# A change to a kernel

A Trainium2 kernel in raw Bass. Each change is traced through the code before it is run; then its result is given, and at the end why.

## The inputs

From the reference program:

~~~python
D_MODEL = 1024
BATCH = 1
SEQ = 256
DEPTH = 2
N_MIXERS = 2
DIFF_HEAD_DIM = 64
DIFF_HEADS = D_MODEL // (2 * DIFF_HEAD_DIM)
MOBA_HEAD_DIM = 64
MOBA_HEADS = D_MODEL // MOBA_HEAD_DIM
MOBA_BLOCK = 256
MOBA_TOPK = 3
Q_BLOCK = 128
MOBA_Q_CHUNK = 16
D_FF = 2816
N_EXPERTS = 8
TOP_K_EXPERTS = 2
D_EXPERT = 3584
NORM_EPS = 1e-6
SUBLN_EPS = 1e-5
N_DIFF_LAYERS = (DEPTH + 1) // 2
N_MOBA_LAYERS = DEPTH // 2
kernel_name = 'hybrid_diffattn_moba_moe_trunk'
_drawn_inputs = setup_inputs
def setup_inputs(seed: int = 0) -> dict:
    key = jax.random.key(seed)
    ks = jax.random.split(key, 18)
    D = D_MODEL
    nrm = jax.random.normal
    return {
        'x': nrm(ks[0], (BATCH, SEQ, D), jnp.float32),
        'norm_mix': 1.0 + 0.02 * nrm(ks[1], (DEPTH, D), jnp.float32),
        'norm_ffn': 1.0 + 0.02 * nrm(ks[2], (DEPTH, D), jnp.float32),
        'diff_w_qkv': nrm(ks[3], (N_DIFF_LAYERS, D, 3 * D), jnp.float32) * D ** -0.5,
        'diff_w_o': nrm(ks[4], (N_DIFF_LAYERS, D, D), jnp.float32) * D ** -0.5,
        'diff_lambda': 0.1 * nrm(ks[5], (N_DIFF_LAYERS, 4, DIFF_HEAD_DIM), jnp.float32),
        'diff_subln': 1.0 + 0.02 * nrm(ks[6], (N_DIFF_LAYERS, 2 * DIFF_HEAD_DIM), jnp.float32),
        'moba_w_qkv': nrm(ks[7], (N_MOBA_LAYERS, D, 3 * D), jnp.float32) * D ** -0.5,
        'moba_w_o': nrm(ks[8], (N_MOBA_LAYERS, D, D), jnp.float32) * D ** -0.5,
        'ffn_w_gate': nrm(ks[9], (N_DIFF_LAYERS, D, D_FF), jnp.float32) * D ** -0.5,
        'ffn_w_up': nrm(ks[10], (N_DIFF_LAYERS, D, D_FF), jnp.float32) * D ** -0.5,
        'ffn_w_down': nrm(ks[11], (N_DIFF_LAYERS, D_FF, D), jnp.float32) * D_FF ** -0.5,
        'moe_router': nrm(ks[12], (N_MOBA_LAYERS, D, N_EXPERTS), jnp.float32) * D ** -0.5,
        'moe_w_gate': nrm(ks[13], (N_MOBA_LAYERS, N_EXPERTS, D, D_EXPERT), jnp.float32) * D ** -0.5,
        'moe_w_up': nrm(ks[14], (N_MOBA_LAYERS, N_EXPERTS, D, D_EXPERT), jnp.float32) * D ** -0.5,
        'moe_w_down': nrm(ks[15], (N_MOBA_LAYERS, N_EXPERTS, D_EXPERT, D), jnp.float32) * D_EXPERT ** -0.5,
        'final_norm': 1.0 + 0.02 * nrm(ks[16], (D,), jnp.float32),
    }
def setup_inputs(seed=0):
    import zlib
    import numpy as np
    out = dict(_drawn_inputs(seed))
    spreads = {}
    factors = {}
    for name, (base, spread) in spreads.items():
        noise = np.random.default_rng([zlib.crc32(name.encode()), seed]).standard_normal(out[name].shape)
        drawn = base * np.exp(spread * noise) if base else spread * noise
        out[name] = __import__('jax').numpy.asarray(drawn.astype(out[name].dtype))
    for name, factor in factors.items():
        out[name] = (out[name] * factor).astype(out[name].dtype)
    return out
~~~

## The kernel

This version passes the check below. Parts that the changes do not touch are left out, as marked.

~~~python
import math
from contextlib import ExitStack
import numpy as np
import concourse.bass as bass
from concourse import mybir
F32 = mybir.dt.float32
F32R = mybir.dt.float32r
I32 = mybir.dt.int32
U32 = mybir.dt.uint32
ALU = mybir.AluOpType
ACT = mybir.ActivationFunctionType
AX = mybir.AxisListType
P = 128
GROUP = 512
RING = 7
HL = 12
AHEAD = 8
# ... lines 18 to 20 left out
def trunk(nc, x, norm_mix, norm_ffn, diff_w_qkv, diff_w_o, diff_lambda, diff_subln, moba_w_qkv, moba_w_o,
          ffn_w_gate, ffn_w_up, ffn_w_down, moe_router, moe_w_gate, moe_w_up, moe_w_down, final_norm, out):
    _, T, D = x.shape
    TB = T // P
    KD = D // P
    FF = ffn_w_gate.shape[2]
    E, DE = moe_w_gate.shape[1], moe_w_gate.shape[3]
    W = 512
    NF = -(-FF // W)
# ... lines 30 to 44 left out
    QKV = [("qk", 0), ("v", 0), ("qk", 1), ("qk", 2), ("v", 1), ("qk", 3)]
# ... lines 46 to 68 left out
    NS = len(slots)
# ... lines 70 to 72 left out
    NG = first_group[NS]
# ... lines 74 to 99 left out
    MAX_ITEMS = E + 3
# ... lines 101 to 104 left out
    with ExitStack() as ctx:
        def sb(name, shape, dt=F32, stack=ctx):
            return stack.enter_context(nc.sbuf_tensor(name, shape, dt))
        def sem(name):
            return ctx.enter_context(nc.semaphore(name))
        raw = ExitStack()
        ring = [sb(f"ring{r}", [P, SLOT], F32, raw) for r in range(RING)]
        raw.close()
        wlo = [sb(f"wlo{r}", [P, SLOT], F32R) for r in range(RING)]
        whi = sb("whi", [P, HL, GROUP], F32R)
        items = ExitStack()
        slot_rows = sb("slot_rows", [P, D], F32, items)
        y_rows = sb("y_rows", [P, D], F32, items)
        items.close()
        xhi = sb("xhi", [P, KD, T], F32R)
        xlo = sb("xlo", [P, KD, T], F32R)
        resT = sb("resT", [P, KD, T])
        rowbuf = sb("rowbuf", [P, TB, D])
        rt = sb("rt", [P, KD, E])
        expert_no = sb("expert_no", [P, E])
        ident = sb("ident", [P, P])
        ones = sb("ones", [P, P])
        before = sb("before", [P, P])
        slotno = sb("slotno", [P, P])
        gain_rows = sb("gain_rows", [40, P])
        gain_cols = sb("gain_cols", [P, 40])
        small = sb("small", [P, 16])
        ssq = sb("ssq", [P, 2, TB])
        rstd = sb("rstd", [P, 2, TB])
# ... lines 134 to 165 left out
        ihi = sb("ihi", [P, KD, P], F32R)
        ilo = sb("ilo", [P, KD, P], F32R)
        yhi = sb("yhi", [P, D], F32R)
# ... lines 169 to 174 left out
        rt_parts = sb("rt_parts", [P, KD, 2 * E], F32R)
# ... lines 176 to 179 left out
        logitT = sb("logitT", [2 * E, T])
        count = pickT[:, :].rearrange("p (a t) -> p a t", a=2)
        chosen = sb("chosen", [P, 2, TB, E])
        member = sb("member", [P, TB, E], F32R)
        pos = sb("pos", [P, 3, E])
        over = sb("over", [P, 5 + E])
        over2 = sb("over2", [P, 2 + E])
        over4 = sb("over4", [P, 4 + E])
        over_before = sb("over_before", [P, E])
        far = sb("far", [P, TB, E])
        jump = sb("jump", [P, E])
        key_jump = sb("key_jump", [P, 2, TB])
        jump_base = sb("jump_base", [P, E])
        first_place = sb("first_place", [P, E])
        place = sb("place", [P, TB, E])
        taken = sb("taken", [P, 2, TB, E])
        hit = sb("hit", [P, 3, E])
        key = sb("key", [P, 2, TB])
        pairs = sb("pairs", [P, 2, TB, 2])
        row_of = sb("row_of", [P, 2, TB], U32)
# ... lines 200 to 204 left out
        extra_f = sb("extra_f", [P, 4])
        extra = sb("extra", [P, 4], I32)
        psA = ctx.enter_context(nc.psum_tensor("psA", [P, 2, W], F32))
        psB = ctx.enter_context(nc.psum_tensor("psB", [P, 2, W], F32))
        psY = ctx.enter_context(nc.psum_tensor("psY", [P, 4, W], F32))
        x_rows = nc.dram_tensor("x_rows", [T + 1, D], F32, kind="Internal").ap()
        out_rows_of = nc.dram_tensor("out_rows_of", [(MAX_ITEMS + 1) * P, D], F32, kind="Internal").ap()
# ... lines 212 to 221 left out
        group_used = sem("group_used")
# ... lines 223 to 231 left out
        sq_done = sem("sq_done")
        sq_added = sem("sq_added")
        norm_mm = sem("norm_mm")
        norm_eps = sem("norm_eps")
        norm_set = sem("norm_set")
# ... lines 237 to 268 left out
        block_done = sem("block_done")
        block_added = sem("block_added")
        thi_done = sem("thi_done")
        tlo_done = sem("tlo_done")
        rowT_mm = sem("rowT_mm")
        rows_set = sem("rows_set")
        logit_mm = sem("logit_mm")
        logitT_out = sem("logitT_out")
        count_set = sem("count_set")
        rowhi_done = sem("rowhi_done")
        rowlo_done = sem("rowlo_done")
# ... lines 280 to 285 left out
        place_set = sem("place_set")
        pos_set = sem("pos_set")
        table_set = sem("table_set")
        pick_set = sem("pick_set")
        gather_mm = sem("gather_mm")
# ... lines 291 to 297 stand in the diff
        table_in = sem("table_in")
        token_set = sem("token_set")
        slot_rows_in = sem("slot_rows_in")
        gate_set = sem("gate_set")
        y_out = sem("y_out")
        y_stored = sem("y_stored")
# ... lines 304 to 315 left out
        stored = sem("stored")
        block = ctx.enter_context(nc.Block())
        def repeat(ap, dim, n):
            layout = [list(d) for d in ap.ap]
# ... lines 320 to 325 stand in the diff
            return t[:, :, :].rearrange("p b n -> p (b n)")[:, 0:w * TB]
        def hid_parts(c):
            if c % 2 == 0:
                return hhi, hlo
            return [t[:, :, :].rearrange("p (b a) n -> p b (a n)", a=2) for t in (ihi, ilo)]
        def blocks(t, first, n):
            return t[:, first:first + n, :].rearrange("p k t -> p (k t)")
        def T_part(which, first, n):
            return blocks(hid_parts(first // 4)[which], first % 4, n)
        def f(ap):
            return ap.bitcast(F32)
# ... lines 337 to 363 left out
        def out_row(tb):
            return blocks(resT, tb * KD // TB, KD // TB)
        def n_items(eng):
            eng.wait_ge(table_set, 1)
            return eng.value_load(extra[0:1, 0:1], min_val=0, max_val=3) + E
        def slot_landed(i, j):
            last = max(s for s in range(NS) if s % RING == (NS + j) % RING)
# ... lines 371 to 375 left out
        GAIN_ROW = (0, 2 * KD, KD, 3 * KD)
        NORM_OF = {0: 0, 2: 1, 3: 2}
        ADDED = {2: 0, 3: 4}
        PARTS = [(half, tb) for half in range(2) for tb in range(TB)]
        def turned(b, q):
            if b == 0:
                return psY[:, q, :]
            return psA[:, q, :] if q < 2 else psY[:, q - 2, :]
        def raw_block(b, q):
            return psY[:, q, :] if b == 0 else blocks(resT, 2 * q, 2)
        def four(ps):
            return ps[:, :, :].rearrange("p b (a t) -> p (b a) t", t=T)
        def half_of(t, half):
            return t[:, :, half * W:(half + 1) * W]
# ... lines 390 to 395 stand in the diff
                sp.dma_start(rowbuf[:, tb, :], x[0, tb * P:(tb + 1) * P, :]).then_inc(x_in[tb], 16)
            for s, (src, groups) in enumerate(slots):
                if s == 2:
                    sp.dma_start(lam, diff_lambda[0].partition_broadcast(P)).then_inc(lam_in, 16)
                    sp.dma_start(rt[:, :, :], moe_router[0].rearrange("(k p) e -> p k e", p=P)).then_inc(router_in, 16)
                if s >= RING:
                    sp.wait_ge(group_used, first_group[s - RING + 1])
                dst = ring[s % RING][:, 0:groups * GROUP]
                if s in paired:
                    dst = dst.rearrange("p (k a n) -> p k a n", a=2, n=T)
                    first = 0
                    if s == 0:
                        for j in range(3):
                            ks = slice(2 * j, 2 * j + 2)
                            for a in range(2):
                                sp.dma_start(dst[:, ks, a, :], src[:, ks, a, :]).then_inc(head_in[j], 16)
                        first = 6
                    for a in range(2):
                        sp.dma_start(dst[:, first:, a, :], src[:, first:, a, :]).then_inc(slot_full[s % RING], 16)
                else:
                    dst = dst.rearrange("p (k n) -> p k n", n=src.shape[2])
                    sp.dma_start(dst, src).then_inc(slot_full[s % RING], 16)
            used_past = sp.alloc_register("used_past")
            sp.reg_mov(used_past, NG + GS * (1 - RING))
            def load(r, dst, src):
                sp.wait_ge(group_used, used_past)
                sp.dma_start(dst, src).then_inc(slot_full[r], 16)
                sp.reg_add(used_past, used_past, GS)
            def item(i, e):
                for j, (kind, c) in enumerate(item_slots):
                    r = (NS + j) % RING
                    if kind == "down":
                        src = moe_w_down[0][e, c * W:(c + 1) * W, :].rearrange("(g p) n -> p g n", p=P)
                    else:
                        w = moe_w_gate if kind == "gate" else moe_w_up
                        src = w[0][e, :, c * W:(c + 1) * W].rearrange("(k p) n -> p k n", p=P)
                    load(r, ring[r][:, :].rearrange("p (k n) -> p k n", n=src.shape[2]), src)
                    if j == RING:
                        sp.wait_ge(y_out, i + 1)
                        sp.dma_start(out_rows_of[bass.ds(i * P, P), :], y_rows[:, :]).then_inc(y_stored, 16)
            with sp.Fori(0, E) as i:
# ... lines 437 to 442 stand in the diff
            r = NS % RING
            load(r, ring[r][:, :].rearrange("p (k n) -> p k n", n=W), cols(moe_w_gate[0], KD, 0, W))
            for tb in range(TB):
                sp.wait_ge(out_rows, tb + 1)
                sp.dma_start(out[0, tb * P:(tb + 1) * P, :], out_row(tb)).then_inc(stored, 16)
            sp.wait_ge(stored, 16 * TB)
        @block.scalar
        def _(act):
            split = [0]
            def split_to(n):
                n = min(-(-n // lo_piece(n)) * lo_piece(n), NG)
                while split[0] < n:
                    m, size = split[0], hi_piece(split[0])
                    s, g = group_of[m]
                    if s == 0 and g < 6:
                        act.wait_ge(head_in[g // 2], 32)
                    elif s == 0 or g == 0:
                        act.wait_ge(slot_full[s % RING], full_at[s])
                    if m >= HL:
                        act.wait_ge(group_used, m + size - HL)
                    nc.scalar.copy(hi_of(m, size), part_of(ring, s, g, size)).then_inc(hi_done, size)
                    split[0] += size
            def squares(b, q):
# ... lines 466 to 469 left out
                if q >= 2:
                    act.wait_ge(sq_added, 4 * NORM_OF[b] + q - 1)
                nc.scalar.activation(sq_next if q else sq_first, blocks(resT, 2 * q, 2), ACT.Square,
                                     scale=D ** -0.5).then_inc(sq_done, 1)
            def normed_hi(b, q):
# ... lines 475 to 478 left out
                for a in range(2):
                    col = GAIN_ROW[NORM_OF[b]] + 2 * q + a
                    ins = nc.scalar.activation(xhi[:, 2 * q + a, :], raw_block(b, q)[:, a * T:(a + 1) * T], ACT.Copy,
                                               scale=gain_cols[:, col:col + 1])
                ins.then_inc(xhi_done, 1)
            def heads_hi(b, first, last):
                for q in range(first, last):
                    bank = turned(b, q)
                    act.wait_ge(turn_done, TURNS[b] + q + 1)
                    if b == 1:
                        ins = nc.scalar.activation(blocks(xhi, 2 * q, 2), bank, ACT.Copy,
                                                   scale=gain_cols[:, 4 * KD:4 * KD + 1])
# ... lines 491 to 493 left out
            def exps(layer, u):
                n = UNITS * layer + u
                keys = (u % TB + 1) * P
                for i in range(2):
                    act.wait_ge(min_done, 2 * n + i + 1)
                    ins = nc.scalar.activation(probs[:, u % 2, i, 0:keys], psY[:, i, 0:keys], ACT.Exp,
                                               scale=-1.0, bias=score_min[:, layer, u, i:i + 1],
                                               accum_out=prob_sum[:, layer, u, i:i + 1])
                ins.then_inc(exp_done, 1)
            def copy_probT(layer, u):
                n = UNITS * layer + u
                blocks = (u % TB + 1) * (1 if layer == 0 else 2)
# ... lines 506 to 524 left out
            def copy_values(layer, idx):
# ... lines 526 to 529 left out
                for tb in range(TB):
                    ins = nc.scalar.activation(val[:, tb, half * W:(half + 1) * W], ps[:, tb, :], ACT.Copy,
                                               scale=rstd_all[:, T + tb:T + tb + 1])
# ... lines 533 to 543 left out
            for layer in range(2):
# ... lines 545 to 596 left out
                for c in range(NF):
# ... lines 598 to 601 left out
                    last = down_slot[c - 1] if 0 < c < NF - 1 else up_slot[c]
# ... lines 603 to 606 left out
                    nc.scalar.copy(flat(hid_parts(c)[0], w), flat(hidT, w)).then_inc(hhi_done, 1)
# ... lines 608 to 615 left out
            nc.scalar.copy(rt_parts[:, :, 0:E], rt[:, :, :]).then_inc(rt_split, 1)
            nc.scalar.copy(ident_r[:, :], ident[:, :])
            nc.scalar.copy(count[:, 0, :], ones[:, :])
            nc.scalar.copy(count[:, 1, :], before[:, :]).then_inc(count_set, 1)
            def item_split(i, first, last):
                for m in range(first, last, 2):
                    j, g = m // GS, m % GS
                    if g == 0:
                        act.wait_ge(slot_full[(NS + j) % RING], slot_landed(i, j))
# ... lines 625 to 634 stand in the diff
                act.wait_ge(m_hidT, i * NE + (c + 1))
# ... lines 636 to 684 stand in the diff
                act.wait_ge(gate_set, i + 1)
                act.wait_ge(y_stored, 16 * (i + 1))
                act.wait_ge(group_used, used_at(i, 0))
                nc.scalar.activation(y_rows[:, :], psY[:, 0:2, :].rearrange("p b n -> p (b n)"), ACT.Copy,
                                     scale=gate_of_slot[:, 0:1]).then_inc(y_out, 1)
                done = AHEAD
                for c in range(NE):
                    stop = GS * (item_slot["gate", c] + 1) + AHEAD
                    item_split(i, done, stop)
                    done = stop
                    if c:
                        hidden_hi(i, c - 1)
                    act.wait_ge(group_used, used_at(i, stop - AHEAD))
                    nc.scalar.activation(hid, psA[:, 0, :], ACT.Silu).then_inc(m_silu, 1)
# ... lines 699 to 707 left out
            for half in range(2):
                act.wait_ge(group_used, used_at(n, 4 * half - 4))
                nc.scalar.activation(yhi[:, half * W:(half + 1) * W], psY[:, half, :], ACT.Copy,
                                     scale=gate_of_slot[:, 0:1]).then_inc(yhi_done, 1)
# ... lines 712 to 718 left out
        def _(pool):
            links = [0]
            def link(ins):
                links[0] += 1
                ins.then_inc(chain_pool, 1)
                pool.wait_ge(chain_pool, links[0])
# ... lines 725 to 751 left out
            def root(norm, at):
                pool.wait_ge(norm_eps, norm + 1)
                nc.gpsimd.tensor_tensor(at, at, halfneg[:, 0:TB], ALU.pow).then_inc(norm_set, 1)
# ... lines 755 to 769 left out
            nc.gpsimd.memset(f(yhi[:, :]), 0.0).then_inc(zero_set, 1)
            pool.wait_ge(zero_set, 1)
            pool.dma_start(x_rows[T:T + 1, :], f(yhi[0:1, :])).then_inc(scratch_set, 16)
            pool.dma_start(table_of.rearrange("(p b) c -> p (b c)", p=P),
                           table[:, :, :].rearrange("p b c -> p (b c)")).then_inc(scratch_set, 16)
# ... lines 775 to 777 left out
            nc.gpsimd.tensor_scalar(first_place[:, :], expert_no[:, :], float(P), None, ALU.mult)
            nc.gpsimd.tensor_scalar(jump_base[:, :], expert_no[:, :], -float(P), float(P * (E - 1)), ALU.mult,
                                    ALU.add).then_inc(scales_set, 1)
            root(3, rstd[:, 0, :])
            tt = nc.gpsimd.tensor_tensor
            pool.wait_ge(pos_set, 1)
            link(nc.gpsimd.tensor_scalar(over[:, 5:5 + E], pos[:, 2, :], float(P), None, ALU.is_gt))
# ... lines 785 to 791 stand in the diff
            link(tt(hit[:, :, :], hit[:, :, :], repeat(over[:, 5:5 + E], 1, 3), ALU.mult))
            link(tt(hit[:, :, :], hit[:, :, :], repeat(expert_no[:, :], 1, 3), ALU.mult))
# ... lines 794 to 808 stand in the diff
                                                 pairs[:, a, tb, :], None).then_inc(pairs_out, 16)
            pool.wait_ge(pairs_out, 16 * 4)
            pool.dma_start(table[:, :, :], table_of.rearrange("(b p) c -> p b c", p=P)).then_inc(table_in, 16)
            pool.wait_ge(table_in, 16)
            n = n_items(pool)
            with pool.Fori(0, n) as i:
                pool.wait_ge(y_out, i + 1)
                nc.gpsimd.tensor_copy(gate_of_slot[:, :], table[:, bass.ds(i + 1, 1), 1]).then_inc(gate_set, 1)
                pool.wait_ge(gather_mm, 2 * i + 2)
                nc.gpsimd.tensor_copy(token_of[:, :], table[:, bass.ds(i + 2, 1), 0]).then_inc(token_set, 1)
                pool.wait_ge(table_in, 16)
                pool.wait_ge(token_set, i + 1)
                nc.gpsimd.indirect_dma_start(slot_rows[:, :], None, x_rows[:, :],
                                             bass.IndirectOffsetOnAxis(token_of[:, 0:1], 0)).then_inc(slot_rows_in, 16)
            nc.gpsimd.tensor_copy(last_token[:, 0:1], table[:, bass.ds(n, 1), 0])
            link(nc.gpsimd.tensor_copy(last_token[:, 1:2], table[:, bass.ds(n, 1), 0]))
            pool.wait_ge(y_stored, 16 * (n + 1))
# ... lines 826 to 829 left out
            for a in range(2):
                if a:
                    pool.wait_ge(back_in, 16 * TB)
                for tb in range(TB):
                    nc.gpsimd.indirect_dma_start(rowbuf[:, tb, :], None, out_rows_of[:, :],
                                                 bass.IndirectOffsetOnAxis(row_of[:, a, tb:tb + 1], 0),
                                                 compute_op=ALU.add).then_inc(back_in, 16)
# ... lines 837 to 844 left out
        def _(dve):
            links = [0]
            def link(ins):
                links[0] += 1
                ins.then_inc(chain_dve, 1)
                dve.wait_ge(chain_dve, links[0])
# ... lines 851 to 860 left out
            def normed_lo(b, q):
                dve.wait_ge(xhi_done, 4 * b + q + 1)
                for a in range(2):
                    k, col = 2 * q + a, GAIN_ROW[NORM_OF[b]] + 2 * q + a
# ... lines 865 to 868 left out
            def heads_lo(b, first, last):
                for q in range(first, last):
                    bank = turned(b, q)
# ... lines 872 to 879 left out
            def add_block(bank, q, signal, n=1):
                r = blocks(resT, 2 * q, 2)
                nc.vector.tensor_tensor(r, bank, r, ALU.add).then_inc(signal, n)
            def add_squares(norm, q, part):
                dve.wait_ge(sq_done, 4 * norm + q + 1)
                if q >= 2:
                    dve.wait_ge(sq_added, 4 * norm + q - 1)
                nc.vector.tensor_tensor(sq_first, sq_first, part, ALU.add).then_inc(sq_added, 1)
# ... lines 888 to 892 left out
            def norm_column(norm):
                dve.wait_ge(norm_mm, norm + 1)
                if norm < 3:
                    dst, src = rstd_all[:, T:T + TB], psY[:, 3, T:T + TB]
# ... lines 897 to 978 left out
            for layer in range(2):
# ... lines 980 to 1060 left out
                for c in range(NF):
# ... lines 1062 to 1077 left out
                    last = down_slot[c - 1] if 0 < c < NF - 1 else up_slot[c]
# ... lines 1079 to 1091 left out
            def item_halve(i, first, last, step=4):
                for m in range(first, last, step):
                    j, g = m // GS, m % GS
                    dve.wait_ge(hi_done, used_at(i, m + step))
                    nc.vector.tensor_tensor(item_part(wlo, j, g, step), item_part(ring, j, g, step),
                                            f(hi_of(NG + m, step)), ALU.subtract).then_inc(lo_done, step)
            def raw_lo(first, n):
                dve.wait_ge(thi_done, first + n)
                nc.vector.tensor_tensor(T_part(1, first, n), blocks(resT, first, n), f(T_part(0, first, n)),
                                        ALU.subtract).then_inc(tlo_done, n)
            def rows_lo(half):
                dve.wait_ge(rowhi_done, half + 1)
                for tb in range(TB):
                    ins = nc.vector.scalar_tensor_tensor(
                        out=half_rows(xlo, half)[:, tb, :], in0=rowbuf[:, tb, half * W:(half + 1) * W],
                        scalar=rstd[:, 0, tb:tb + 1], in1=f(half_rows(xhi, half)[:, tb, :]), op0=ALU.mult, op1=ALU.subtract)
                ins.then_inc(rowlo_done, 1)
            halve_to(NG)
# ... lines 1110 to 1133 stand in the diff
            dve.wait_ge(logit_half, 1)
            link(nc.vector.tensor_tensor(logit[:, :, :], pair[:, :, 1, :], logit[:, :, :], ALU.add))
            for tb in range(TB):
                ins = nc.vector.max(top[:, tb, :], logit[:, tb, :])
# ... lines 1138 to 1144 left out
            nc.vector.tensor_tensor(member[:, :, :], chosen[:, 0, :, :], chosen[:, 1, :, :], ALU.add).then_inc(member_set, 1)
# ... lines 1146 to 1148 left out
            nc.vector.tensor_tensor(place[:, :, :], psA[:, 0, 0:TB * E].rearrange("p (b e) -> p b e", e=E),
                                    repeat(first_place[:, :], 1, TB), ALU.add).then_inc(place_set, 1)
            dve.wait_ge(place_set, 1)
            link(nc.vector.tensor_tensor(taken[:, :, :, :], chosen[:, :, :, :], repeat(place[:, :, :], 1, 2), ALU.mult))
            link(nc.vector.tensor_reduce(out=key[:, :, :], in_=taken[:, :, :, :], axis=AX.X, op=ALU.add))
            def first_one_hots():
                for tb in range(TB):
                    ins = nc.vector.tensor_scalar(eqA[:, tb, :], slotno[:, :], key[:, 0, tb:tb + 1], None, ALU.is_equal)
                ins.then_inc(pick_set, 1)
            def one_hots():
                dve.wait_ge(pick_set, 1)
                for tb in range(TB):
                    ins = nc.vector.scalar_tensor_tensor(
                        out=pick[:, tb, :], in0=slotno[:, :], scalar=key[:, 1, tb:tb + 1], in1=eqA[:, tb, :],
# ... lines 1163 to 1173 stand in the diff
                nc.vector.tensor_tensor(hlo[:, :, place_of(c)], psB[:, 1, :].rearrange("p (b t) -> p b t", t=P),
                                        f(hhi[:, :, place_of(c)]), ALU.subtract).then_inc(m_hlo, 1)
            first_one_hots()
# ... lines 1177 to 1201 stand in the diff
                done = AHEAD
                for c in range(NE):
                    stop = GS * (item_slot["gate", c] + 1) + AHEAD
                    item_halve(i, done, stop)
                    if c:
                        hidden_lo(i, c - 1)
                    done, stop = stop, GS * (item_slot["up", c] + 1) + AHEAD
# ... lines 1209 to 1211 left out
                    dve.wait_ge(group_used, used_at(i, stop - AHEAD))
                    nc.vector.tensor_tensor(hid, psB[:, 0, :], hid, ALU.mult).then_inc(m_hid, 1)
# ... lines 1214 to 1221 left out
            for half in range(2):
                ws = slice(half * W, (half + 1) * W)
                dve.wait_ge(yhi_done, half + 1)
                nc.vector.scalar_tensor_tensor(out=ylo[:, ws], in0=psY[:, half, :], scalar=gate_of_slot[:, 0:1],
                                               in1=f(yhi[:, ws]), op0=ALU.mult, op1=ALU.subtract).then_inc(ylo_done, 1)
            dve.wait_ge(back_in, 16 * 2 * TB)
            for part, (half, tb) in enumerate(PARTS):
                dve.wait_ge(scatter_mm, part + 1)
                ps, r = psA[:, half, :] if tb else psY[:, 2 + half, :], rowbuf[:, tb, half * W:(half + 1) * W]
                nc.vector.tensor_tensor(r, ps, r, ALU.add).then_inc(add_done, 1)
# ... lines 1232 to 1237 left out
        def _(pe):
            mm = nc.tensor.matmul
# ... lines 1240 to 1290 left out
            def qkv_group(layer, idx, g):
                kind, j = QKV[idx]
                if g == 0 and idx >= 2:
                    last, at = QKV[idx - 2]
# ... lines 1295 to 1362 left out
            def weigh_values(layer, u):
# ... lines 1364 to 1369 left out
                wide = P // heads
                for i in range(heads):
                    for kb in range(tb + 1):
                        c = pair * P + i * wide
# ... lines 1374 to 1382 stand in the diff
            nc.tensor.transpose(psA[:, 0, 0:4 * KD + 1], gain_rows[0:4 * KD + 1, :],
                                ident[0:4 * KD + 1, 0:4 * KD + 1]).then_inc(gains_T, 1)
            pe.wait_ge(consts, 1)
            for tb in range(TB):
                pe.wait_ge(x_in[tb], 16)
                for k in range(KD):
                    ins = nc.tensor.transpose(psY[:, k // 2, k % 2 * T + tb * P:k % 2 * T + (tb + 1) * P],
# ... lines 1390 to 1457 left out
            ins.then_inc(block_done, 1)
            for fb in range(4):
                for n in (end - 5, end - 2, end - 1):
                    ins = last_block(n, fb, n == end - 1)
                if fb == 1:
                    ins.then_inc(block_done, 1)
                if fb == 3:
                    ins.then_inc(group_used, 5)
            def turn_rows(half, tb):
                for k in range(4 * half, 4 * half + 4):
# ... lines 1468 to 1495 stand in the diff
            mm(psA[:, 0, E:2 * E], count[:, 1, :], member[:, 1, :], start=True, stop=False)
# ... lines 1497 to 1509 stand in the diff
                if part:
                    ins.then_inc(gather_mm, 1)
            def turn_slots(i, q):
                pe.wait_ge(slot_rows_in, 16 * i)
                for k in range(4 * q, 4 * q + 4):
                    ins = nc.tensor.transpose(psY[:, 2 + q, (k % 4) * P:(k % 4 + 1) * P], slot_rows[:, k * P:(k + 1) * P],
                                              ident[:, :])
                ins.then_inc(gather_mm, 1)
# ... lines 1518 to 1522 left out
            def item_slot_products(i, j):
# ... lines 1524 to 1530 left out
                for g in range(GS):
# ... lines 1532 to 1540 left out
                    if j == 0:
                        pe.wait_ge(ilo_done, KD * i + (g + 1))
                    if kind == "down":
                        half, k = divmod(g, FBW) if j == IS - 1 else (g % 2, g // 2)
                        ins = three(psY[:, half, :], hhi[:, k, place_of(c)], hlo[:, k, place_of(c)], wh, wl,
                                    c == 0 and k == 0, c == NE - 1 and k == FBW - 1)
                    else:
# ... lines 1548 to 1561 stand in the diff
                    item_slot_products(i, j)
                    if kind == "gate" and c:
                        hidden_turn(i, c - 1)
            pe.wait_ge(ilo_done, KD * n + KD)
# ... lines 1566 to 1587 left out
~~~

## The check

Each version is built for the chip and then run in the instruction-level simulator with its race detector on. The run must end, and the outputs must be finite and agree with the reference within bounds. A version can fail by a data race, a semaphore race, a deadlock, NaN or inf, wrong values, a read of memory that it has not written, or a refusal by the build. The simulator fills memory that was never written with NaN and refuses most reads of bytes that still belong to an earlier tile.

## Change 1, to the kernel above

~~~diff
--- before.py
+++ after.py
@@ -291,7 +291,6 @@
         ihi_done = sem("ihi_done")
         ilo_done = sem("ilo_done")
         zero_set = sem("zero_set")
-        xn_set = sem("xn_set")
         scratch_set = sem("scratch_set")
         pairs_set = sem("pairs_set")
         pairs_out = sem("pairs_out")
@@ -320,6 +319,8 @@
             return bass.AP(ap.tensor, ap.offset, layout[:dim] + [[0, n]] + layout[dim:])
         def half_rows(t, half):
             return t[:, :, :].rearrange("p k t -> p (k t)").rearrange("p (b h n) -> p b h n", b=TB, n=W)[:, :, half, :]
+        def row_parts(t, tb):
+            return t[:, :, :].rearrange("p k t -> p (k t)")[:, tb * D:(tb + 1) * D]
         def place_of(c):
             return slice(c % 2 * P, c % 2 * P + P)
         def flat(t, w):
@@ -390,6 +391,10 @@
         def half_of_bank(half):
             return psY[:, 2 * half:2 * half + 2, :]
         sq_first, sq_next = blocks(hidT, 0, 2), blocks(hidT, 2, 2)
+        raw_sq = (sq_first, sq_next, rowbuf[:, 1, 0:W], rowbuf[:, 1, W:D])
+        SUMMED = 4 * 3 + 2
+        def slot_bank(i, q):
+            return psY[:, q, :] if i is None else psY[:, 2 + q, :]
         @block.sync
         def _(sp):
             for tb in range(TB):
@@ -437,6 +442,7 @@
                 item(i, i)
             n = n_items(sp)
             with sp.If(n > E):
+                sp.wait_ge(table_set, 2)
                 with sp.Fori(E, n) as i:
                     e = sp.value_load(extra[0:1, bass.ds(i - (E - 1), 1)], min_val=0, max_val=E - 1)
                     item(i, e)
@@ -625,10 +631,10 @@
                     act.wait_ge(group_used, used_at(i, m + 2 - HL))
                     nc.scalar.copy(hi_of(NG + m, 2), item_part(ring, j, g, 2)).then_inc(hi_done, 2)
             def gather_hi(i, q):
-                act.wait_ge(gather_mm, 2 * i + (q + 1))
+                act.wait_ge(gather_mm, q + 1 if i is None else 2 * i + (q + 1))
                 for a in range(4):
                     col = GAIN_ROW[3] + 4 * q + a
-                    ins = nc.scalar.activation(ihi[:, 4 * q + a, :], psY[:, 2 + q, a * P:(a + 1) * P], ACT.Copy,
+                    ins = nc.scalar.activation(ihi[:, 4 * q + a, :], slot_bank(i, q)[:, a * P:(a + 1) * P], ACT.Copy,
                                                scale=gain_cols[:, col:col + 1])
                 ins.then_inc(ihi_done, 1)
             def hidden_hi(i, c):
@@ -636,49 +642,49 @@
                 nc.scalar.copy(hhi[:, :, place_of(c)], psB[:, 1, :].rearrange("p (b t) -> p b t", t=P)).then_inc(m_hhi, 1)
             def raw_hi(first, n):
                 nc.scalar.copy(T_part(0, first, n), blocks(resT, first, n)).then_inc(thi_done, n)
-            def raw_square(dst, first):
-                nc.scalar.activation(dst, blocks(resT, first, 2), ACT.Square, scale=D ** -0.5).then_inc(sq_done, 1)
-            split_to(NG)
-            item_split(0, 0, AHEAD // 2)
-            for q in range(2):
-                act.wait_ge(block_added, 2 * q + 2)
-                raw_hi(2 * q, 2)
-            for q in range(2):
-                raw_square(sq_next if q else sq_first, 2 * q)
-            act.wait_ge(zero_set, 1)
-            act.dma_start(out_rows_of[E * P:(MAX_ITEMS + 1) * P, :].rearrange("(b p) n -> p b n", p=P),
-                          repeat(f(yhi[:, :]), 1, MAX_ITEMS + 1 - E)).then_inc(y_stored, 16)
-            act.wait_ge(block_added, 6)
-            raw_hi(4, 2)
-            act.wait_ge(sq_added, 4 * 3 + 1)
-            raw_square(sq_next, 4)
-            for k in range(6, KD):
-                act.wait_ge(block_added, k + 1)
-                raw_hi(k, 1)
-            raw_square(rowbuf[:, 1, W:D], 6)
-            act.wait_ge(logit_mm, 1)
-            nc.scalar.copy(logitT[:, :], psA[0:2 * E, 0, 0:T]).then_inc(logitT_out, 1)
-            for half in range(2):
+            def raw_square(q):
+                nc.scalar.activation(raw_sq[q], blocks(resT, 2 * q, 2), ACT.Square, scale=D ** -0.5).then_inc(sq_done, 1)
+            def rows_out(half):
                 act.wait_ge(rowT_mm, 2 * half + 2)
-                if half == 1:
-                    act.wait_ge(sq_added, 4 * 3 + 3)
                 nc.scalar.copy(half_of(rowbuf, half), half_of_bank(half)).then_inc(rows_set, 1)
-                if half == 0:
-                    item_split(0, AHEAD // 2, AHEAD - 2)
-            act.wait_ge(place_set, 1)
-            nc.scalar.copy(pos[:, :, :], psA[:, 0, 0:3 * E].rearrange("p (b e) -> p b e", e=E)).then_inc(pos_set, 1)
-            act.wait_ge(norm_set, 4)
-            for half in range(2):
+            def rows_hi(half):
                 act.wait_ge(rows_set, half + 1)
                 for tb in range(TB):
                     ins = nc.scalar.activation(half_rows(xhi, half)[:, tb, :], rowbuf[:, tb, half * W:(half + 1) * W],
                                                ACT.Copy, scale=rstd[:, 0, tb:tb + 1])
                 ins.then_inc(rowhi_done, 1)
+            split_to(NG)
+            item_split(0, 0, AHEAD - 2)
+            for q in range(2):
+                act.wait_ge(block_added, 2 * q + 2)
+                raw_hi(2 * q, 2)
+            raw_square(0)
+            act.wait_ge(block_added, 6)
+            raw_hi(4, 2)
+            raw_square(1)
+            raw_square(2)
+            for k in range(6, KD):
+                act.wait_ge(block_added, k + 1)
+                raw_hi(k, 1)
+            raw_square(3)
+            act.wait_ge(logit_mm, 1)
+            nc.scalar.copy(logitT[:, :], psA[0:2 * E, 0, 0:T]).then_inc(logitT_out, 1)
+            act.wait_ge(sq_added, SUMMED)
+            rows_out(0)
+            act.wait_ge(zero_set, 1)
+            act.dma_start(out_rows_of[E * P:(MAX_ITEMS + 1) * P, :].rearrange("(b p) n -> p b n", p=P),
+                          repeat(f(yhi[:, :]), 1, MAX_ITEMS + 1 - E)).then_inc(y_stored, 16)
+            act.wait_ge(norm_set, 4)
+            rows_hi(0)
+            act.wait_ge(place_set, 1)
+            nc.scalar.copy(pos[:, :, :], psA[:, 0, 0:3 * E].rearrange("p (b e) -> p b e", e=E)).then_inc(pos_set, 1)
+            rows_out(1)
+            rows_hi(1)
             act.wait_ge(wdiff, 1)
             nc.scalar.activation(wtmp[:, 0, :], wtmp[:, 1, :], ACT.Exp).then_inc(wexp, 1)
             nc.scalar.activation(small[:, 8:9], ones[:, 0:1], ACT.Silu)
             for q in range(2):
-                gather_hi(0, q)
+                gather_hi(None, q)
             n = n_items(act)
             with act.Fori(0, n) as i:
                 item_split(i, AHEAD - 2, AHEAD)
@@ -785,7 +791,11 @@
             link(tt(over2[:, 2:2 + E], over[:, 4:4 + E], over[:, 3:3 + E], ALU.add))
             link(tt(over4[:, 4:4 + E], over2[:, 2:2 + E], over2[:, 0:E], ALU.add))
             link(tt(over_before[:, :], over4[:, 4:4 + E], over4[:, 0:E], ALU.add))
-            tt(extra_f[:, 0:1], over_before[:, E - 1:E], over[:, 4 + E:5 + E], ALU.add)
+            link(tt(extra_f[:, 0:1], over_before[:, E - 1:E], over[:, 4 + E:5 + E], ALU.add))
+            nc.gpsimd.tensor_copy(extra[:, 0:1], extra_f[:, 0:1]).then_inc(table_set, 1)
+            pool.wait_ge(rowhi_done, 2)
+            for tb in range(TB):
+                pool.dma_start(x_rows[tb * P:(tb + 1) * P, :], f(row_parts(xhi, tb))).then_inc(scratch_set, 16)
             for s in range(3):
                 ins = nc.gpsimd.tensor_scalar(hit[:, s, :], over_before[:, :], float(s), None, ALU.is_equal)
             link(ins)
@@ -794,15 +804,25 @@
             for w in (4, 2):
                 link(tt(hit[:, :, 0:w], hit[:, :, 0:w], hit[:, :, w:2 * w], ALU.add))
             link(tt(extra_f[:, 1:4], hit[:, :, 0], hit[:, :, 1], ALU.add))
-            nc.gpsimd.tensor_copy(extra[:, :], extra_f[:, :]).then_inc(table_set, 1)
-            pool.wait_ge(rows_set, 2)
+            nc.gpsimd.tensor_copy(extra[:, 1:4], extra_f[:, 1:4]).then_inc(table_set, 1)
+            link(nc.gpsimd.tensor_scalar(jump[:, :], over_before[:, :], float(P), None, ALU.mult))
+            link(tt(jump[:, :], jump[:, :], jump_base[:, :], ALU.add))
+            link(nc.gpsimd.tensor_scalar(far[:, :, :], pos[:, 0:TB, :], float(P), None, ALU.is_ge))
+            link(tt(far[:, :, :], far[:, :, :], repeat(jump[:, :], 1, TB), ALU.mult))
+            pool.wait_ge(pick_set, 2)
+            link(tt(taken[:, :, :, :], chosen[:, :, :, :], repeat(far[:, :, :], 1, 2), ALU.mult))
+            for w in (4, 2, 1):
+                link(tt(taken[:, :, :, 0:w], taken[:, :, :, 0:w], taken[:, :, :, w:2 * w], ALU.add))
+            link(tt(key_jump[:, :, :], key[:, :, :], taken[:, :, :, 0], ALU.add))
+            link(nc.gpsimd.tensor_scalar(key_jump[:, :, :], key_jump[:, :, :], float(P), None, ALU.add))
+            nc.gpsimd.tensor_copy(row_of[:, :, :], key_jump[:, :, :]).then_inc(pairs_set, 1)
+            pool.wait_ge(rowlo_done, 2)
+            pool.wait_ge(scratch_set, 16 * 4)
             for tb in range(TB):
-                tt(out_row(tb), rowbuf[:, tb, :], repeat(rstd[:, 0, tb], 1, D), ALU.mult).then_inc(xn_set, 1)
-            for tb in range(TB):
-                pool.wait_ge(xn_set, tb + 1)
-                pool.dma_start(x_rows[tb * P:(tb + 1) * P, :], out_row(tb)).then_inc(scratch_set, 16)
+                pool.dma_start(x_rows[tb * P:(tb + 1) * P, :], f(row_parts(xlo, tb)),
+                               accum_op=ALU.add).then_inc(scratch_set, 16)
             pool.wait_ge(pairs_set, 2)
-            pool.wait_ge(scratch_set, 16 * 4)
+            pool.wait_ge(scratch_set, 16 * 6)
             for a in range(2):
                 for tb in range(TB):
                     nc.gpsimd.indirect_dma_start(table_of[:, :], bass.IndirectOffsetOnAxis(row_of[:, a, tb:tb + 1], 0),
@@ -1110,24 +1130,26 @@
             dve.wait_ge(rt_split, 1)
             nc.vector.tensor_tensor(rt_parts[:, :, E:2 * E], rt[:, :, :], f(rt_parts[:, :, 0:E]),
                                     ALU.subtract).then_inc(rt_split, 1)
-            item_halve(0, 0, AHEAD // 2)
+            item_halve(0, 0, AHEAD // 2, 2)
             dve.wait_ge(block_done, 1)
             for q in range(2):
                 add_block(psA[:, q, :], q, block_added, 2)
+            dve.wait_ge(block_done, 2)
+            add_block(psB[:, 0, :], 2, block_added, 2)
             for q in range(2):
                 raw_lo(2 * q, 2)
-            add_squares(3, 1, sq_next)
-            dve.wait_ge(block_done, 2)
-            add_block(psB[:, 0, :], 2, block_added, 2)
-            raw_lo(4, 2)
             dve.wait_ge(group_used, NG)
             for a in range(2):
                 r = resT[:, 6 + a, :]
                 nc.vector.tensor_tensor(r, psB[:, 1, a * T:(a + 1) * T], r, ALU.add).then_inc(block_added, 1)
+            raw_lo(4, 2)
             for a in range(2):
                 raw_lo(6 + a, 1)
-            add_squares(3, 2, sq_next)
-            add_squares(3, 3, rowbuf[:, 1, W:D])
+            for q in range(2):
+                dve.wait_ge(sq_done, 4 * 3 + 2 * q + 2)
+                if q:
+                    dve.wait_ge(sq_added, SUMMED - 1)
+                nc.vector.tensor_tensor(raw_sq[q], raw_sq[2 * q], raw_sq[2 * q + 1], ALU.add).then_inc(sq_added, 1)
             dve.wait_ge(logit_mm, 2)
             pair = psA[:, 1, 0:2 * TB * E].rearrange("p (b h e) -> p b h e", h=2, e=E)
             nc.vector.tensor_copy(logit[:, :, :], pair[:, :, 0, :]).then_inc(logit_half, 1)
@@ -1163,11 +1185,11 @@
                         op0=ALU.is_equal, op1=ALU.add)
                 ins.then_inc(pick_set, 1)
             def gather_lo(i, q):
-                dve.wait_ge(ihi_done, 2 * i + (q + 1))
+                dve.wait_ge(ihi_done, q + 1 if i is None else 2 * i + (q + 1))
                 for a in range(4):
                     k, col = 4 * q + a, GAIN_ROW[3] + 4 * q + a
                     nc.vector.scalar_tensor_tensor(
-                        out=ilo[:, k, :], in0=psY[:, 2 + q, a * P:(a + 1) * P], scalar=gain_cols[:, col:col + 1],
+                        out=ilo[:, k, :], in0=slot_bank(i, q)[:, a * P:(a + 1) * P], scalar=gain_cols[:, col:col + 1],
                         in1=f(ihi[:, k, :]), op0=ALU.mult, op1=ALU.subtract).then_inc(ilo_done, 1)
             def hidden_lo(i, c):
                 dve.wait_ge(m_hhi, i * NE + (c + 1))
@@ -1177,25 +1199,16 @@
             one_hots()
             rows_lo(0)
             nc.vector.tensor_tensor(wtmp[:, 0, :], top[:, :, 1], top[:, :, 0], ALU.subtract).then_inc(wtmp_set, 1)
+            item_halve(0, AHEAD // 2, AHEAD - 2, 2)
             dve.wait_ge(wtmp_set, 1)
             nc.vector.tensor_tensor(wtmp[:, 1, :], wtmp[:, 0, :], rstd[:, 0, :], ALU.mult).then_inc(wdiff, 1)
             rows_lo(1)
-            item_halve(0, AHEAD // 2, AHEAD - 2, 2)
-            dve.wait_ge(table_set, 1)
-            link(nc.vector.scalar_tensor_tensor(out=jump[:, :], in0=over_before[:, :], scalar=float(P),
-                                                in1=jump_base[:, :], op0=ALU.mult, op1=ALU.add))
-            link(nc.vector.scalar_tensor_tensor(out=far[:, :, :], in0=pos[:, 0:TB, :], scalar=float(P),
-                                                in1=repeat(jump[:, :], 1, TB), op0=ALU.is_ge, op1=ALU.mult))
-            link(nc.vector.tensor_tensor(taken[:, :, :, :], chosen[:, :, :, :], repeat(far[:, :, :], 1, 2), ALU.mult))
-            link(nc.vector.tensor_reduce(out=key_jump[:, :, :], in_=taken[:, :, :, :], axis=AX.X, op=ALU.add))
-            nc.vector.scalar_tensor_tensor(out=row_of[:, :, :], in0=key[:, :, :], scalar=float(P), in1=key_jump[:, :, :],
-                                           op0=ALU.add, op1=ALU.add).then_inc(pairs_set, 1)
+            gather_lo(None, 0)
             dve.wait_ge(wexp, 1)
             link(nc.vector.tensor_scalar(wtmp[:, 1, :], wtmp[:, 0, :], 1.0, None, ALU.add))
             link(nc.vector.reciprocal(pairs[:, 0, :, 1], wtmp[:, 1, :]))
             nc.vector.tensor_tensor(pairs[:, 1, :, 1], pairs[:, 0, :, 1], wtmp[:, 0, :], ALU.mult).then_inc(pairs_set, 1)
-            for q in range(2):
-                gather_lo(0, q)
+            gather_lo(None, 1)
             n = n_items(dve)
             with dve.Fori(0, n) as i:
                 item_halve(i, AHEAD - 2, AHEAD, 2)
@@ -1374,9 +1387,9 @@
                         ins = mm(psY[:, 3, i * wide:(i + 1) * wide], probsT[:, u % 2, i * (tb + 1) + kb, :],
                                  val[:, kb, c:c + wide], start=kb == 0, stop=kb == tb)
                 ins.then_inc(pv_done, 1)
-            def keep_clock(n):
+            def keep_clock(n, bank=None):
                 for _ in range(n):
-                    nc.tensor.transpose(psB[:, 1, 0:P], ident[:, :], ident[:, :])
+                    nc.tensor.transpose((psB[:, 1, :] if bank is None else bank)[:, 0:P], ident[:, :], ident[:, :])
             pe.wait_ge(ident_set, 1)
             keep_clock(16)
             pe.wait_ge(gains_in, 16 * 3)
@@ -1468,28 +1481,31 @@
                     ins = nc.tensor.transpose(psY[:, 2 * half + tb, k % 4 * P:(k % 4 + 1) * P],
                                               resT[:, k, tb * P:(tb + 1) * P], ident[:, :])
                 ins.then_inc(rowT_mm, 1)
+            def logits(first, last):
+                for k in range(first, last):
+                    pe.wait_ge(tlo_done, k + 1)
+                    for which in (0, 1):
+                        ins = mm(psA[0:2 * E, 0, 0:T], rt_parts[:, k, :], T_part(which, k, 1),
+                                 start=k == 0 and which == 0, stop=k == KD - 1 and which == 1)
+                return ins
             pe.wait_ge(rt_split, 2)
-            for k in range(KD):
-                pe.wait_ge(tlo_done, k + 1)
-                for which in (0, 1):
-                    ins = mm(psA[0:2 * E, 0, 0:T], rt_parts[:, k, :], T_part(which, k, 1), start=k == 0 and which == 0,
-                             stop=k == KD - 1 and which == 1)
-            ins.then_inc(logit_mm, 1)
-            turn_rows(0, 0)
+            logits(0, 4)
+            keep_clock(4, psA[:, 1, :])
+            logits(4, KD).then_inc(logit_mm, 1)
+            for tb in range(TB):
+                turn_rows(0, tb)
             pe.wait_ge(logitT_out, 1)
             for tb in range(TB):
                 ins = nc.tensor.transpose(psA[:, 1, 2 * tb * E:2 * (tb + 1) * E], logitT[:, tb * P:(tb + 1) * P],
                                           ident[0:2 * E, 0:2 * E])
             ins.then_inc(logit_mm, 1)
-            turn_rows(0, 1)
-            pe.wait_ge(sq_added, 4 * 3 + 3)
-            for tb in range(TB):
-                for a in range(2):
-                    ins = mm(psB[:, 0, tb:tb + 1], sq_first[:, a * T + tb * P:a * T + (tb + 1) * P], ones[:, 0:1],
-                             start=a == 0, stop=a == 1)
+            pe.wait_ge(sq_added, SUMMED)
+            for q in range(2):
+                for tb in range(TB):
+                    for a in range(2):
+                        ins = mm(psB[:, 0, tb:tb + 1], raw_sq[q][:, a * T + tb * P:a * T + (tb + 1) * P], ones[:, 0:1],
+                                 start=q == 0 and tb == 0 and a == 0, stop=q == 1 and a == 1, skip_group_check=True)
             ins.then_inc(norm_mm, 1)
-            for tb in range(TB):
-                turn_rows(1, tb)
             pe.wait_ge(count_set, 1)
             pe.wait_ge(member_set, 1)
             mm(psA[:, 0, 0:E], count[:, 1, :], member[:, 0, :], start=True, stop=True)
@@ -1497,13 +1513,15 @@
             mm(psA[:, 0, E:2 * E], count[:, 0, :], member[:, 0, :], start=False, stop=True)
             mm(psA[:, 0, 2 * E:3 * E], count[:, 0, :], member[:, 0, :], start=True, stop=False)
             mm(psA[:, 0, 2 * E:3 * E], count[:, 0, :], member[:, 1, :], start=False, stop=True).then_inc(pos_mm, 1)
+            for tb in range(TB):
+                turn_rows(1, tb)
             rows_hi = xhi[:, :, :].rearrange("p k t -> p (k t)")
             rows_lo = xlo[:, :, :].rearrange("p k t -> p (k t)")
             def gather_part(q, part):
                 rows_ = (rows_hi, rows_lo)[part]
                 for tb in range(TB):
                     for k in range(4 * q, 4 * q + 4):
-                        ins = mm(psY[:, 2 + q, (k % 4) * P:(k % 4 + 1) * P],
+                        ins = mm(psY[:, q, (k % 4) * P:(k % 4 + 1) * P],
                                  rows_[:, tb * D + k * P:tb * D + (k + 1) * P], pick[:, tb, :],
                                  start=part == 0 and tb == 0 and k % 4 == 0, stop=part == 1 and tb == TB - 1,
                                  skip_group_check=True)
@@ -1548,14 +1566,15 @@
                         ps = (psA if kind == "gate" else psB)[:, 0, :]
                         ins = three(ps, ihi[:, g, :], ilo[:, g, :], wh, wl, g == 0, g == KD - 1)
                     ins.then_inc(group_used, 1)
-            keep_clock(10)
+            keep_clock(9)
             pe.wait_ge(pick_set, 2)
             for q in range(2):
                 pe.wait_ge(rowhi_done, q + 1)
                 gather_part(q, 0)
-            for q in range(2):
+                keep_clock(4)
                 pe.wait_ge(rowlo_done, q + 1)
                 gather_part(q, 1)
+            keep_clock(8)
             n = n_items(pe)
             with pe.Fori(0, n) as i:
                 for j, (kind, c) in enumerate(item_slots):
~~~

### Trace

1. Hunks in order.
- `xn_set` is removed. `row_parts`, `raw_sq` (hidT twice, two halves of `rowbuf[:, 1]`), `SUMMED = 14` and `slot_bank` (psY 0/1 for `None`, psY 2/3 otherwise) are new.
- SP: `table_set` 2 is awaited inside the `If`.
- ACT: `gather_hi(None, q)` reads psY bank q; squares, row copies, the zero DMA and `item_split` are reordered.
- Pool: `extra` is written in two parts; the row_of arithmetic moves here; x_rows is filled from xhi, then xlo is accumulated into it.
- DVE: halving by 2, adds and squares reordered, row_of removed, `gather_lo(None, q)` reads psY bank q.
- PE: `logits` is split around `keep_clock` in psA bank 1, norm sums form one group in psB bank 0, row turns move, and `gather_part` writes psY bank q.

2. Does the count of `sq_added` agree? Earlier waits use `4 * NORM_OF[b] + q - 1`, so norm 3 starts from 12. The new loop adds at q=0 and q=1, giving 13 and 14. `SUMMED` is 14, and the q=1 add waits for 13 before it writes `raw_sq[1]`. `sq_done` reaches 13, 14, 15, 16, and the adds wait for 14 and 16. The counts close.

3. Can `rows_out(0)` overwrite squares still needed in rowbuf? It writes `rowbuf[:, :, 0:W]`, which includes `raw_sq[2]`. DVE reads `raw_sq[2]` and `raw_sq[3]` in the add that yields 14, and ACT waits `SUMMED` first. PE reads only `raw_sq[0]` and `raw_sq[1]`, both in hidT. Closed.

4. Norm sums: start is set only at q=0, tb=0, a=0. The Trainium skill's PSUM page says that this clears the bits of the whole bank for the written quadrants. Column tb=1 is then first written with its bit clear, so it overwrites; the three later products add. A start at tb=1 would have cleared column 0's bit, and none is there. Both columns get four terms. The old content of psB bank 0 was read by `add_block(psB[:, 0, :], 2, ...)`, which precedes DVE's adds of the squares.

5. Does `keep_clock(4, psA[:, 1, :])` destroy a block not yet added? `logits(0, 4)` ends with a wait for `tlo_done` 4. `raw_lo(2, 2)` gives that count after `thi_done`, after `block_added` 4, after DVE has read psA banks 0 and 1. The logits group is open in bank 0, while the transposes clear bits only in bank 1. Closed.

6. Early `item_split(0, 0, 6)`: m=4 waits `used_at(0, -6)`, which by the constants is NG-6. The final visible increment is 5, so NG-5 appears to stand before it. Even a later release would not close a cycle, because those last products need groups already split by `split_to(NG)`. `item_halve(0, 0, 4, 2)` waits NG+2 and NG+4; the later call waits NG+6, which ACT supplies.

7. x_rows: `half_rows` places tb, half, n at tb*1024 + half*512 + n, and `row_parts` takes [tb*1024, (tb+1)*1024), so the layouts agree. The hi DMAs wait `rowhi_done` 2. `scratch_set` has 32 from the zero row and the table, then 64 with the hi rows. The accumulating DMAs wait for 64, the full total, and for `rowlo_done` 2; the final wait is 96. The skill's DMA page puts accumulation on the GpSimd queue, which issues here. The gather reads x_rows after 96. Closed.

8. `table_set`: increment 1 follows the linked column 0. Readers with `n_items` load only `extra[0:1, 0:1]`. Increment 2 comes from the same engine after several links, and SP waits for 2 before it reads columns 1 to 3. Bytes written by the second copy are disjoint from column 0.

9. row_of on Pool: pos is covered by `pos_set`; chosen, key and the old reads of taken by `pick_set` 2, which DVE raises after the linked reduce. jump = P*over_before + jump_base; far = (pos >= P)*jump. The tree 4, 2, 1 sums all eight experts. key + sum + P equals the old expression. Each dependent Pool step is linked. `pairs_set` gets one from Pool and one from DVE, and the wait is for both.

10. Progress: Pool waits `rowhi_done` 2 after it has raised `norm_set` 4. ACT's second row copy needs `rowT_mm` 4, raised by PE after pos products that depend on member, not on row_of. DVE needs no late Pool value before `rows_lo(1)`. No cycle appears.

11. New bank use in the gather: PE writes psY 0 and 1. `rows_out(0)` read both earlier; `gather_part(0, 0)` waits `rowhi_done` 1, which follows `rows_set` 1. The first down product overwrites these banks only after the j=0 waits, up to `ilo_done` 8, so DVE's reads are complete. PE against the readers is ordered.

12. Are the two readers ordered with each other? For each q, DVE waits `ihi_done` q+1, so it follows ACT's `gather_hi`. But ACT goes on into iteration 0: `item_split(0, 6, 8)`, then `wait_ge(gate_set, 1)`, `wait_ge(y_stored, 16)`, `wait_ge(group_used, used_at(i, 0))`, then `activation(y_rows[:, :], psY[:, 0:2, :]...)`. That reads banks 0 and 1 over all columns.

13. DVE meanwhile runs `gather_lo(None, 1)`, reading `psY[:, 1, ...]` four times after `ihi_done` 2. Does any ACT wait cover it? `group_used` NG was reached before the expert loop. `y_stored` 16 is ACT's own zero DMA. `gate_set` in Pool's loop follows `y_out` 1, so the value 1 at i=0 must come from an earlier, unprinted increment; the printed DVE and Pool lines around the gather raise none. ACT's table wait is old as well. `ilo_done` is not awaited by ACT. No printed line orders the reads.

14. Before the change, the gather used banks 2 and 3 while this dummy y read used 0 and 1, so they were apart. The PSUM page states that ScalarE and VectorE reads of one bank and quadrant collide, reads against reads included. The code treats such pairs with care elsewhere: ACT's pos copy waits `place_set`, DVE's completed read of psA bank 0, although `pos_mm` would satisfy the data.

15. Does timing keep them apart? DVE has four 128-column operations; ACT has a two-group copy plus loop entry. These are of similar length, and DVE can still be behind its `wexp` chain. The separation is not guaranteed.

16. Counts, layouts and values close. The one fault found is the unordered pair of reads of psY bank 1 (bank 0 likewise) by ACT's first y copy and DVE's `gather_lo(None, ...)`. It depends on the check treating two reads as a bank conflict. The forecast is a PSUM bank conflict, with a pass as the close alternative.

Verdict before the run: it fails with a data race (chance of passing: 42 in 100).

### Result

The version failed with a data race.

~~~text
PsumBankConflict: PSUM bank conflict (core 0): Activation READ(psY) and the earlier DVE READ(psY) both use PSUM bank 4, partitions 0-31, and nothing orders them: the earlier instruction is DVE instruction #516 and engine Activation is only synchronized with DVE instructions through #512.
Prior Instruction I-2846 : DVE TensorScalarPtr out=[dt.float32r@ilo_set+384:[[1024, 128], [1, 128]]] in=[dt.float32@psY_set+384:[[2048, 128], [1, 128]], dt.float32@gain_cols_set+27:[[40, 128], [1, 1]], dt.float32@ihi_set+384:[[1024, 128], [1, 128]]] op0=AluOpType.mult reverse0=False op1=AluOpType.subtract reverse1=False apply_transpose=False is_tensor_scalar_addr=False is_scalar_tensor_tensor=True is_tensor_tensor_scan=False negate_second_output=False  update:S[ilo_done]++1
Current Instruction I-1267 : ACT Activation wait:S[group_used]>=R[Activation_tmp_1264] out=[dt.float32@y_rows_set:[[1024, 128], [1, 1024]]] in=[dt.float32@psY_set:[[2048, 128], [1, 1024]], 0, dt.float32@gate_of_slot_set:[[1, 128], [1, 1]], 0] func=ActivationFunctionType.Copy  update:S[y_out]++1
~~~

## Trying a fix

Steps 12 and 13 found it: `psY` bank 4 is `psY[:, 0, :]`, #516 the last `gather_lo(None, 0)` read. ACT needs `ilo_done` at `KD`. The same `y_rows` copy also overlays `xhi`'s second row block, which Pool's new DMA reads, so it needs `scratch_set` 64 too.

~~~diff
--- before.py
+++ after.py
@@ -686,4 +686,6 @@
             for q in range(2):
                 gather_hi(None, q)
+            act.wait_ge(ilo_done, KD)
+            act.wait_ge(scratch_set, 16 * 4)
             n = n_items(act)
             with act.Fori(0, n) as i:
~~~

Eight DVE increments end both `psY` reads, and 64 completes the DMAs from `xhi`. Neither producer needs a later ACT step: `ihi_done`, `wexp`, `hi_done` and `rowhi_done` are already supplied. Later `ilo_done` increments follow on DVE, and the accumulating DMAs follow Pool's own wait for 64, so no semaphore race should arise. A second fault in left-out lines, perhaps another overlay or the accumulated values, remains the main risk; a pass is likelier. Chance of passing: 80 in 100.

The patched version passed the check.

The run confirms that the two waits together pass; neither was tested alone, and the patched version was not run on a chip. The patch cures the `psY` pair with little extra order: standing before `n_items(act)`, both waits also hold back `item_split(0, AHEAD - 2, AHEAD)`, an overlap that waits just before the first y copy would keep. The `xhi` hazard was read from the allocation order and never reported by a message.

## Why change 1 failed

The deciding rule is the Trainium skill's PSUM page: ScalarE and VectorE on one bank and quadrant at once collide, reads against reads included, and the readers mostly get wrong data. Before the change the gather used `psY[:, 2 + q, :]` and the dummy y copy `psY[:, 0:2, :]`, so the two reads never shared a bank. A chip would be harmed whenever the two overlap in time (not run).

For `y_rows`, the rule is that memory may be reused only after a read in flight has ended, which for a DMA is shown by its full completion count. Before the change no printed DMA read `xhi`.

The trace in hindsight. The forecast was right; steps 12 to 14 decided it.
- Step 13 follows `gather_lo(None, 1)`, but the message names q = 0. Step 16 covers that only as "bank 0 likewise".
- Step 15, "DVE has four 128-column operations", does not give the whole count: the unordered reads are eight, four per q. The `wexp` chain cannot hold back q = 0, which is issued before that wait.

Step 13 on `gate_set` and step 6 on `used_at` rested on left-out lines; the message settles the first for this pair. It also settles step 16's doubt that two reads count.

Step 7 missed a likely second hazard: `items.close()` apparently lets `y_rows` share memory with `xhi`, now read by Pool's DMA. No run showed it by itself; the patched version waits for `scratch_set` 64 against it.

To carry over. When a PSUM result moves to another bank, list every engine that reads or writes the new bank, dummy first-iteration reads included. Then find what orders each pair of accesses by two different engines to one bank and 32-partition quadrant, reads against reads too. When a DMA gains a new source, look for every buffer that shares its memory.
